# A change to a kernel

A Trainium2 kernel in raw Bass for eight cores. Each change is traced through the code before it is run; then its result is given, and at the end why.

## The inputs

From the reference program:

~~~python
D_MODEL = 1024
BATCH = 8
SEQ = 2048
DEPTH = 2
CTX_LEN = 256
GRID_W = 64
INNER = D_MODEL
HEAD_DIM = 64
A_WIDTH = INNER // 2
B_WIDTH = INNER - A_WIDTH
B_HEADS = B_WIDTH // HEAD_DIM
B_KV_HEADS = B_HEADS // 4
KV_WIDTH = B_KV_HEADS * HEAD_DIM
CONV_WIDTH = 31
Q_BLOCK = 128
ROPE_THETA = 10000.0
C_WIDTH = INNER // 2
C_GROUPS = 4
C_GROUP_DIM = C_WIDTH // C_GROUPS
D_WIDTH = INNER - C_WIDTH
D_HEADS = D_WIDTH // HEAD_DIM
NA_ROWS = 8
NA_COLS = 16
EPS = 1e-6
NEG_INF = -1e30
N_AB = (DEPTH + 1) // 2
N_CD = DEPTH // 2
AB_Q_OFF = 2 * A_WIDTH
AB_K_OFF = AB_Q_OFF + B_WIDTH
AB_V_OFF = AB_K_OFF + KV_WIDTH
AB_Z_OFF = AB_V_OFF + KV_WIDTH
AB_IN = AB_Z_OFF + INNER
CD_Q_OFF = C_WIDTH
CD_K_OFF = CD_Q_OFF + D_WIDTH
CD_V_OFF = CD_K_OFF + D_WIDTH
CD_Z_OFF = CD_V_OFF + D_WIDTH
CD_IN = CD_Z_OFF + INNER
def setup_inputs(seed: int = 0) -> dict:
    key = jax.random.key(seed)
    ks = iter(jax.random.split(key, 32))
    nrm = lambda shape, s: jax.random.normal(next(ks), shape, jnp.float32) * s
    gain = lambda shape: 1.0 + nrm(shape, 0.05)
    return {
        "x": nrm((BATCH, SEQ, D_MODEL), 1.0),
        "c": nrm((BATCH, D_MODEL), 1.0),
        "ctx": nrm((BATCH, CTX_LEN, D_MODEL), 1.0),
        "c_ctx": nrm((D_MODEL,), 1.0),
        "ab_w_ada": nrm((N_AB, D_MODEL, 3 * D_MODEL), 0.5 * D_MODEL ** -0.5),
        "ab_b_ada": nrm((N_AB, 3 * D_MODEL), 0.01),
        "ab_norm_g": gain((N_AB, D_MODEL)),
        "ab_w_in": nrm((N_AB, D_MODEL, AB_IN), D_MODEL ** -0.5),
        "ab_conv_w": nrm((N_AB, CONV_WIDTH, A_WIDTH), CONV_WIDTH ** -0.5),
        "ab_conv_b": nrm((N_AB, A_WIDTH), 0.01),
        "ab_ln_g": gain((N_AB, A_WIDTH)),
        "ab_ln_b": nrm((N_AB, A_WIDTH), 0.01),
        "ab_q_norm_g": gain((N_AB, HEAD_DIM)),
        "ab_k_norm_g": gain((N_AB, HEAD_DIM)),
        "ab_w_out": nrm((N_AB, INNER, D_MODEL), INNER ** -0.5),
        "cd_w_ada": nrm((N_CD, D_MODEL, 3 * D_MODEL), 0.5 * D_MODEL ** -0.5),
        "cd_b_ada": nrm((N_CD, 3 * D_MODEL), 0.01),
        "cd_norm_g": gain((N_CD, D_MODEL)),
        "cd_w_in": nrm((N_CD, D_MODEL, CD_IN), D_MODEL ** -0.5),
        "cd_w_fourier": nrm((N_CD, C_GROUPS, C_GROUP_DIM, C_GROUP_DIM), C_GROUP_DIM ** -0.5),
        "cd_rpb": nrm((N_CD, D_HEADS, 2 * NA_ROWS - 1, 2 * NA_COLS - 1), 0.1),
        "cd_w_out": nrm((N_CD, INNER, D_MODEL), INNER ** -0.5),
        "final_norm_g": gain((D_MODEL,)),
    }
~~~

## The kernel

This version passes the check below. Parts that the changes do not touch are left out, as marked.

~~~python
import numpy as np
from contextlib import ExitStack
import ml_dtypes
import concourse.bass as bass
import concourse.mybir as mybir
from concourse.bass_utils import run_bass_kernel_spmd
F32 = mybir.dt.float32
BF16 = mybir.dt.bfloat16
AF = mybir.ActivationFunctionType
ALU = mybir.AluOpType
AX = mybir.AxisListType
D = 1024
S = 2048
LC = 256
T = S + LC
NT = 18
NTL = 16
KC = 8
EPS = 1e-6
AB_IN = 2816
CD_IN = 3072
NEG = -30000.0
NPE = 15
BLOCKS = [(0, 512), (512, 512), (1024, 512), (1536, 512), (2048, 256)]
OB5 = [(0, 512), (512, 512), (1024, 512), (1536, 512), (2048, 271)]
KB = [(0, 4), (4, 4), (8, 4), (12, 4), (16, 2)]
class Arena:
# ... lines 28 to 33 left out
    def alloc(self, free_shape, dtype):
        n = int(np.prod(free_shape))
        sz = 4 if dtype == F32 else 2
        self.off = (self.off + 63) // 64 * 64
        nb = n * sz
        assert self.off + nb <= self.n, (self.off, nb, self.n)
        v = self.t[:, self.off // 2:(self.off + nb) // 2]
        self.off += nb
        if dtype == F32:
            v = v.bitcast(F32)
        if len(free_shape) == 2:
            v = v.rearrange("p (a b) -> p a b", a=free_shape[0])
        elif len(free_shape) == 3:
            v = v.rearrange("p (a b c) -> p a b c", a=free_shape[0], b=free_shape[1])
        return v
class Own:
    def __init__(self, sem):
        self.sem = sem
        self.n = 0
    def __call__(self, ins):
        ins.then_inc(self.sem, 1)
        self.n += 1
        return self.n
V_L = [dict(bada=16, g=40), dict(bada=60, g=84)]
V_CB, V_LNG, V_LNB = 48, 52, 56
# ... lines 59 to 100 stand in the diff
    def din(name, shape, dt=F32):
        return nc.dram_tensor(name, list(shape), dt, kind="ExternalInput").ap()
    def sb(name, shape, dt):
# ... lines 104 to 110 stand in the diff
    vecs = din("vecs", [NV, 128])
    ident_d = din("ident", [128, 128])
    rope_d = din("rope", [128, NT * 128])
    gqk_d = din("gqk", [2, 64])
    conv_w_d = din("conv_w", [31, 512])
    w_ada_d = [din("w_ada0", [D, 3072]), din("w_ada1", [D, 3072])]
    b_gate_d = [din("b_gate0", [D]), din("b_gate1", [D])]
    w_in_d = [din("w_in0", [D, AB_IN]), din("w_in1", [D, CD_IN])]
    w_out_d = [din("w_out0", [D, D]), din("w_out1", [D, D])]
    w_four_d = din("w_four", [4, 128, 128])
# ... lines 121 to 123 left out
    bm_d = din("bm", [128, 4, 2 * NP * 128])
    fg_d = din("final_g", [D])
    xs1 = nc.dram_tensor("xs1", [T, D], F32, kind="Internal").ap()
    out_d = nc.dram_tensor("out", [S, D], F32, kind="ExternalOutput").ap()
    HT = sb("HT", [128, KC, T], BF16)
    YT = sb("YT", [128, KC, T], BF16)
    W0 = sb("W0", [128, KC, 1024], BF16)
    W1 = sb("W1", [128, KC, 512], BF16)
# ... lines 132 to 134 left out
    MOD = sb("MOD", [128, 4, KC], F32)
    ident32 = sb("ident32", [128, 128], F32)
    identb = sb("identb", [128, 128], BF16)
# ... lines 138 to 145 left out
    SCB = sb("SCB", [128, KC, 2], BF16)
    CCSC = sb("CCSC", [128, 256], BF16)
    WC = sb("WC", [128, 4, 128], BF16)
    AR_BYTES = 88 * 1024
    ARt = sb("ARENA", [128, AR_BYTES // 2], BF16)
    AR = Arena(ARt, AR_BYTES)
    PSt = [stack.enter_context(nc.psum_tensor(f"PS{i}", [128, 1024], F32)) for i in range(4)]
    def bank(i):
        return PSt[i // 2][:, (i % 2) * 512:(i % 2 + 1) * 512]
    def bankb(i):
        return bank(i).bitcast(BF16)
    s_bar = sem("phase_ends")
# ... lines 158 to 166 stand in the diff
    def phase_end(e, name):
        k = phase_no.get(name, 0) + 1
        phase_no[name] = k
        e.drain().then_inc(s_bar, 1)
        e.wait_ge(s_bar, 5 * k)
    def wload(pool, Wt, s, src, c0, n, d0=0):
        pool.dma_start(out=Wt[:, :, d0:d0 + n],
                       in_=src.rearrange("(k q) n -> q k n", q=128)[:, :, c0:c0 + n]).then_inc(s, 16)
    d_id, d_gqk, d_vl, d_cwl, d_c16 = sem("ident_landed"), sem("gqk_landed"), sem("vecs_landed"), sem("convw_landed"), sem("ccsc_wc_landed")
# ... lines 176 to 197 left out
    def dve_setup(dve):
        dve.memset(ONESM[:], 1.0 / 512.0).then_inc(su_dve, 1)
        dve.wait_ge(d_id, 16)
        dve.tensor_copy(identb[:], ident32[:]).then_inc(su_dve, 1)
# ... lines 202 to 208 left out
    def act_setup(act):
        act.wait_ge(su_dve, 3)
        act.activation(SC32[:], VT[:, 0:16], AF.Silu).then_inc(su_act, 1)
# ... lines 212 to 219 left out
    def pool_adaln(pool, l):
        for blk in range(6):
            if blk >= 2:
                pool.wait_ge(ad_pe, AD_N * l + blk - 1)
            Wt, s = (W0, d_w0) if blk % 2 == 0 else (W1, d_w1)
            wload(pool, Wt, s, w_ada_d[l], blk * 512, 512)
    def pe_adaln(pe, l):
        for blk in range(6):
            if blk % 2 == 0:
                Wt = W0
                pe.wait_ge(d_w0, w0_at[f'ada{l}_{blk}'])
            else:
                Wt = W1
                pe.wait_ge(d_w1, w1_at[f'ada{l}_{blk}'])
            if blk < 4:
                for jj in range(4):
                    j = blk * 4 + jj
                    for k in range(KC):
                        m = pe.matmul(bank(2)[:, j * 2:j * 2 + 2], Wt[:, k, jj * 128:(jj + 1) * 128], SCB[:, k, :],
                                      start=(k == 0), stop=(k == KC - 1))
                m.then_inc(ad_pe, 1)
            else:
                if blk == 4:
                    pe.wait_ge(ad_scr, l + 1)
                for wsel in range(2):
                    if blk == 5:
                        pe.wait_ge(ad_dve, 4 * l + wsel + 1)
                    for k in range(KC):
                        m = pe.matmul(bank(3 + wsel), SCR[:, wsel * 8 + k, :], Wt[:, k, 0:512],
                                      start=(k == 0), stop=(k == KC - 1))
                    m.then_inc(ad_pe, 1)
    def dve_adaln(dve, l):
        vb, vg = V_L[l]['bada'], V_L[l]['g']
        dve.tensor_copy(SCR, SC32[:, 0:16].unsqueeze(2).broadcast_to([128, 16, 128])).then_inc(ad_scr, 1)
        dve.wait_ge(d_bg, 16 * (l + 1))
        for half in range(2):
            for wsel in range(2):
                dve.wait_ge(ad_pe, AD_N * l + 4 + 2 * half + wsel + 1)
                sl = slice(half * 512, (half + 1) * 512)
                dve.tensor_tensor(GATE[:, wsel, sl], bank(3 + wsel), BG[:, sl], op=ALU.add).then_inc(ad_dve, 1)
        pm = bank(2)[:, 0:32].rearrange("p (j w) -> p j w", w=2)
        for wsel in range(2):
            o_dve(dve.tensor_tensor(MOD[:, 2 * wsel, :], pm[:, 0:8, wsel], VT[:, vb:vb + 8], op=ALU.add))
            k = o_dve(dve.tensor_tensor(MOD[:, 2 * wsel + 1, :], pm[:, 8:16, wsel], VT[:, vb + 8:vb + 16], op=ALU.add))
            dve.wait_ge(o_dve.sem, k)
            o_dve(dve.scalar_tensor_tensor(MOD[:, 2 * wsel + 1, :], MOD[:, 2 * wsel + 1, :], 1.0, VT[:, vg:vg + 8],
                                           op0=ALU.add, op1=ALU.mult))
# ... lines 267 to 273 left out
    for ph, n, m in (('norm0', NT, 2), ('out0', NT, 3), ('norm1', NT, 2), ('out1', NTL, 3)):
# ... lines 275 to 277 left out
    def xsrc(l, t):
        if l == 0:
            return x[t * 128:(t + 1) * 128, :] if t < NTL else ctx[(t - NTL) * 128:(t - NTL + 1) * 128, :]
# ... lines 281 to 287 left out
    def act_norm(act, l):
# ... lines 289 to 294 left out
        for t in range(NT):
# ... lines 296 to 299 left out
            for c in range(4):
                i = act.activation(HT[:, c, t * 128:(t + 1) * 128], bank((t % 2) * 2)[:, c * 128:(c + 1) * 128], AF.Identity,
                                   scale=MOD[:, 2 * wsel + 1, c:c + 1], bias=MOD[:, 2 * wsel, c:c + 1])
# ... lines 303 to 307 left out
    def dve_norm(dve, l):
        def scale_x(t):
            dve.wait_ge(nm_sq, NT * l + t + 1)
            dve.tensor_scalar(MSQ[:, t:t + 1], SS[:, t:t + 1], 1.0 / D, EPS, op0=ALU.mult, op1=ALU.add).then_inc(nm_msq, 1)
# ... lines 312 to 314 left out
            dve.tensor_scalar(XH[t % 2], XT[t % 2][:], RS[:, t:t + 1], None, op0=ALU.mult).then_inc(nm_xh, 1)
# ... lines 316 to 345 left out
    ND = 31 - NPE
    def pool_conv(pool):
# ... lines 348 to 352 left out
        for cc in range(4):
            if cc >= 2:
                pool.wait_ge(cv_tap, 5 * (cc - 1))
            pool.tensor_tensor(DGs[cc % 2], identb[:].unsqueeze(1).broadcast_to([128, NPE, 128]),
                               CW[:, cc, 0:NPE].unsqueeze(2).broadcast_to([128, NPE, 128]), op=ALU.mult).then_inc(cv_dg, 1)
            for bi, (b0, bn) in enumerate(BLOCKS):
# ... lines 359 to 365 left out
                pool.tensor_tensor(GLUs[cc % 2][:, pos:pos + bn], AVs[n % 2][:, 0:bn], SIGs[n % 2][:, 0:bn],
                                   op=ALU.mult).then_inc(cv_glu, 1)
# ... lines 368 to 370 left out
    def pe_conv(pe):
        n = 0
        for cc in range(4):
            for bi, (b0, bn) in enumerate(BLOCKS):
                if n == 0:
                    pe.wait_ge(d_w0, w0_at['conv'])
# ... lines 377 to 403 left out
    def act_conv(act):
        def castout(c):
            act.wait_ge(cv_dve, c + 1)
            act.activation(YT[:, c, 0:S], ACCs[c % 2][:, 0:S], AF.Copy)
            act.activation(YT[:, c, S:T], ACCs[c % 2][:, 2063:2319], AF.Copy).then_inc(cv_cast, 1)
# ... lines 409 to 469 left out
    AR.off = attn_mark
# ... lines 471 to 484 left out
    def nr_args(name):
        if name[0] == 'k':
            b = int(name[1:])
            t0, nt = KB[b]
# ... lines 489 to 495 left out
    def act_nr(act, name):
        t0, nt, hpt, src, dst, gsel, cq, sq = nr_args(name)
# ... lines 498 to 503 left out
    def pool_nr(pool, name):
        t0, nt, hpt, src, dst, gsel, cq, sq = nr_args(name)
# ... lines 506 to 508 left out
    def dve_nr(dve, name):
        t0, nt, hpt, src, dst, gsel, cq, sq = nr_args(name)
# ... lines 511 to 516 left out
        dve.tensor_scalar(SSQ[:, 0:nh], SSQ[:, 0:nh], 1.0 / 64, EPS, op0=ALU.mult, op1=ALU.add).then_inc(nr_ms, 1)
# ... lines 518 to 521 left out
        dve.tensor_tensor(qn4, src.rearrange("p t (h d) -> p t h d", h=hpt),
                          SSQ[:, 0:nh].rearrange("p (t h) -> p t h", t=nt).unsqueeze(3).broadcast_to([128, nt, hpt, 64]),
                          op=ALU.mult).then_inc(nr_rd, 1)
# ... lines 525 to 548 left out
        dve.tensor_tensor(dst[:, :, :, :, 1], ta, tb, op=ALU.add).then_inc(nr_done, 1)
# ... lines 550 to 556 left out
    def pe_kv(pe, b):
        t0, nt = KB[b]
# ... lines 559 to 566 left out
    def act_kv(act, b):
        t0, nt = KB[b]
# ... lines 569 to 578 left out
        act.activation(KRs[b % 2][:, 0:nt, :, 64:128], KRs[b % 2][:, 0:nt, :, 0:64], AF.Copy).then_inc(kv_dup, 1)
    def pe_kt(pe, b):
        t0, nt = KB[b]
# ... lines 582 to 591 left out
    def act_kt(act, b):
        t0, nt = KB[b]
        act.wait_ge(kb_pe, b + 1)
        act.activation(KT2[:, :, t0 * 128:(t0 + nt) * 128], bankb(7)[:, 0:2 * nt * 128].rearrange("p (h n) -> p h n", h=2),
                       AF.Copy).then_inc(kb_act, 1)
# ... lines 597 to 605 left out
    def dve_qt(dve, t, qs, bsel):
        qab = QABs[bsel]
        src3 = bankb(7)[:, 0:512].rearrange("p (a n) -> p a n", a=4)
        dve.wait_ge(pb_pe, t + 1)
        o_dve(dve.tensor_copy(qab[0:64, :, 0, qs * 128:(qs + 1) * 128], src3[0:64]))
        dve.tensor_copy(qab[64:128, :, 1, qs * 128:(qs + 1) * 128], src3[64:128]).then_inc(pb_dve, 1)
    def act_ln_stats(act, b):
        b0, bn = BLOCKS[b]
# ... lines 614 to 625 left out
        act.activation(MNs[b % 2][:, 0:bn], bank(0)[:, 0:bn], AF.Copy).then_inc(ln_mn, 1)
        act.wait_ge(ln_ve, b + 1)
        act.activation(VEs[b % 2][:, 0:bn], VEs[b % 2][:, 0:bn], AF.Sqrt).then_inc(ln_sd, 1)
    def pe_ln_stats(pe, b):
        b0, bn = BLOCKS[b]
# ... lines 631 to 641 left out
    def dve_ln_stats(dve, b):
        b0, bn = BLOCKS[b]
# ... lines 644 to 646 left out
        dve.scalar_tensor_tensor(VE[:, 0:bn], bank(1)[:, 0:bn], EPS, M2[:, 0:bn], op0=ALU.add, op1=ALU.subtract).then_inc(ln_ve, 1)
        dve.wait_ge(ln_sd, b + 1)
        dve.reciprocal(VE[:, 0:bn], VE[:, 0:bn]).then_inc(ln_rstd, 1)
    def pe_ln_z(pe, b):
        b0, bn = BLOCKS[b]
# ... lines 652 to 659 left out
    def act_ln_z(act, b):
        b0, bn = BLOCKS[b]
        for cc in range(4):
# ... lines 663 to 666 left out
            act.activation(SZs[b % 2][:, cc, 0:bn], bank(2 + u % 2)[:, 0:bn], AF.Silu).then_inc(lz_act, 1)
    def dve_ln_out(dve, b):
        b0, bn = BLOCKS[b]
        for cc in range(4):
# ... lines 671 to 679 left out
            dve.tensor_tensor(T1[:, 0:bn], T1[:, 0:bn], VEs[b % 2][:, 0:bn], op=ALU.mult).then_inc(lp_t, 1)
            dve.wait_ge(lp_si, u + 1)
            dve.wait_ge(lz_act, u + 1)
            dve.tensor_tensor(YT[:, cc, b0:b0 + bn], T1[:, 0:bn], SZs[b % 2][:, cc, 0:bn], op=ALU.mult).then_inc(lp_y, 1)
    def act_ln_out(act, b):
        b0, bn = BLOCKS[b]
# ... lines 686 to 697 left out
    def pe_prep(pe):
        pe.wait_ge(d_w1, w1_at['convz'])
        pe_ln_stats(pe, 0)
        pe_ln_z(pe, 0)
        pe.wait_ge(d_w0, w0_at['qkv'])
# ... lines 703 to 744 left out
    for b, (q0, qn) in enumerate(BLOCKS):
# ... lines 746 to 756 left out
    def pe_attn(pe):
        def qk(n):
            b, pr, kt, first, last = steps[n]
            qn = BLOCKS[b][1]
            if n == first_of[b] and b > 0:
                pe.wait_ge(pb_dve, BLOCKS[b][0] // 128 + qn // 128)
# ... lines 763 to 769 left out
        for n, (b, pr, kt, first, last) in enumerate(steps):
# ... lines 771 to 785 left out
            pe.matmul(bank(5)[:, 0:qn], VA3[:, kt, kv, 64:192], PTs[n % 3][:, 1, 0:qn], start=first, stop=last).then_inc(aq_pv, 1)
# ... lines 787 to 789 left out
        pe.wait_ge(d_w1, w1_at['attnz'])
# ... lines 791 to 801 left out
    def act_attn(act):
        unit = 0
        for n, (b, pr, kt, first, last) in enumerate(steps):
# ... lines 805 to 811 left out
            act.activation(PTs[n % 3][:, :, 0:qn], PSt[n % 2][:, :].rearrange("p (a n) -> p a n", a=2)[:, :, 0:qn],
                           AF.Exp).then_inc(aq_ex, 1)
            if last:
# ... lines 815 to 818 left out
                act.activation(OB[:, 0:qn], bank(5)[:, 0:qn], AF.Copy).then_inc(aq_o, 1)
# ... lines 820 to 822 left out
        for j in range(4):
            for (b0, bn) in BLOCKS:
# ... lines 825 to 829 left out
                act.activation(SZ2[n % 2][:, 0:bn], bank(6 + n % 2)[:, 0:bn], AF.Silu).then_inc(az_act, 1)
                n += 1
    def dve_attn(dve):
        unit = 0
        for n, (b, pr, kt, first, last) in enumerate(steps):
            q0, qn = BLOCKS[b]
# ... lines 836 to 844 left out
            if last:
# ... lines 846 to 850 left out
                dve.tensor_tensor(YT[64:128, 4 + pr, q0:q0 + qn], OB[64:128, 0:qn], RR[64:128, 0:qn], op=ALU.mult).then_inc(aq_y, 1)
# ... lines 852 to 855 left out
        for j in range(4):
            for (b0, bn) in BLOCKS:
                dve.wait_ge(az_act, n + 1)
                dve.tensor_tensor(YT[:, 4 + j, b0:b0 + bn], YT[:, 4 + j, b0:b0 + bn], SZ2[n % 2][:, 0:bn], op=ALU.mult).then_inc(az_y, 1)
# ... lines 860 to 874 left out
    def sp_out(sp, l):
        last = l == 1
# ... lines 877 to 908 left out
    def pe_out(pe, l):
        ntile = NTL if l == 1 else NT
        pe.wait_ge(d_w0, w0_at[f'out{l}'])
# ... lines 912 to 919 left out
    def dve_out(dve, l):
        last = l == 1
        ntile = NTL if last else NT
        def tail(t):
            dve.wait_ge(po_sq, t + 1)
            dve.tensor_scalar(MSQ[:, t:t + 1], SS[:, t:t + 1], 1.0 / D, EPS, op0=ALU.mult, op1=ALU.add).then_inc(po_ms, 1)
# ... lines 926 to 928 left out
            dve.scalar_tensor_tensor(XN[t % 4], XN[t % 4], RS[:, t:t + 1], FG, op0=ALU.mult, op1=ALU.mult).then_inc(po_y, 1)
        for t in range(ntile):
# ... lines 931 to 934 left out
            for half in range(2):
# ... lines 936 to 938 left out
                dve.tensor_tensor(OTMP[:, sl], bank(2 * (t % 2) + half), GATE[:, wsel, sl], op=ALU.mult).then_inc(po_t, 1)
                dve.wait_ge(po_t, u + 1)
                dve.tensor_tensor(XN[t % 4][:, sl], OTMP[:, sl], XT3[t % 3][:, sl], op=ALU.add).then_inc(po_xn, 1)
# ... lines 942 to 978 left out
        for kb in range(2):
# ... lines 980 to 992 left out
    def pe_four(pe):
        pe.wait_ge(d_w0, w0_at['four'])
        for t in range(NTL):
            if t >= 2:
                pe.wait_ge(ff_act, t - 1)
            for k in range(KC):
                m = pe.matmul(bank(t % 2), HT[:, k, t * 128:(t + 1) * 128], W0[:, k, 0:512], start=(k == 0), stop=(k == KC - 1))
            m.then_inc(ff_pe, 1)
        pe.wait_ge(d_c16, 32)
        pe.wait_ge(d_w1, w1_at['fourz'])
        n = 0
        for kb in range(2):
            for trig in range(2):
                u = 2 * kb + trig
                for half in range(2):
                    pe.wait_ge(d_db[n % 2], 16 * (n // 2 + 1))
                    if half == 0:
                        pe.wait_ge(ff_act, NTL)
# ... lines 1011 to 1019 left out
            mt0, mn = mirror(kb)
            for g in range(4):
                v = 4 * kb + g
                if g == 0:
                    pe.wait_ge(fd_a, 4 * (kb + 1))
                    pe.wait_ge(fd_d, 4 * (kb + 1))
# ... lines 1026 to 1034 left out
                pe_zproj(pe, g, kb * 512, 512, 4)
                pe_zproj(pe, g, mt0, mn, 5)
        pe.wait_ge(d_nyq, 16)
        for g in range(4):
            for lc in range(NTL):
                m = pe.matmul(bank(0)[:, g * 2:g * 2 + 2], Fm[:, lc, g * 128:(g + 1) * 128], NYQ, start=(lc == 0), stop=(lc == NTL - 1))
# ... lines 1041 to 1051 left out
    def act_four(act):
        for t in range(NTL):
            act.wait_ge(ff_pe, t + 1)
            act.activation(Fm[:, t, :], bank(t % 2), AF.Copy).then_inc(ff_act, 1)
        n = 0
        for kb in range(2):
            for trig in range(2):
                u = 2 * kb + trig
                act.wait_ge(fdb_pe, 2 * (u + 1))
                if kb == 1:
                    act.wait_ge(fc_pe, 4)
                for g in (0, 2):
                    act.activation(PQ[:, trig, g, :], bank(g), AF.Copy).then_inc(fd_a, 1)
            mt0, mn = mirror(kb)
            for g in range(4):
                v = 4 * kb + g
# ... lines 1068 to 1070 left out
                act.activation(UB, bank(4), AF.Copy).then_inc(fc_u, 1)
# ... lines 1072 to 1074 left out
                act.activation(SZa[:, 0:512], bank(4), AF.Silu).then_inc(fz_act, 1)
                act.wait_ge(fz_pe, 2 * v + 2)
                act.activation(SZb[:, 0:mn], bank(5)[:, 0:mn], AF.Silu).then_inc(fz_act, 1)
        act.wait_ge(fn_pe, 1)
        act.activation(PN, bank(0)[:, 0:8].rearrange("p (g n) -> p g n", g=4), AF.Copy).then_inc(fn_act, 1)
        for g in range(4):
            act.wait_ge(fn_pe, 2 * g + 2)
            act.activation(FRN, bank(1)[:, 0:2], AF.Copy).then_inc(fn_act, 1)
# ... lines 1083 to 1085 left out
            act.activation(SZN, bank(3)[:, 0:2], AF.Silu).then_inc(fz_act, 1)
    def dve_four(dve):
        for kb in range(2):
            for trig in range(2):
                u = 2 * kb + trig
                dve.wait_ge(fdb_pe, 2 * (u + 1))
                if kb == 1:
# ... lines 1093 to 1095 left out
            for g in range(4):
                v = 4 * kb + g
                b0 = kb * 512
# ... lines 1099 to 1101 left out
                dve.tensor_tensor(FRa, UB, bank(5), op=ALU.add).then_inc(fc_fr, 1)
                dve.tensor_tensor(FRb, UB, bank(5), op=ALU.subtract).then_inc(fc_fr, 1)
                dve.wait_ge(fw_pe, v + 1)
                dve.wait_ge(fz_act, 2 * v + 1)
                dve.tensor_tensor(YT[:, g, b0:b0 + 512], bank(6), SZa, op=ALU.mult).then_inc(fy, 1)
                dve.wait_ge(fz_act, 2 * v + 2)
                if kb == 0:
                    dve.tensor_tensor(YT[:, g, 2047:1536:-1], bank(7)[:, 1:512], SZb[:, 510::-1], op=ALU.mult).then_inc(fy, 1)
                else:
                    dve.tensor_tensor(YT[:, g, 1536:1024:-1], bank(7)[:, 0:512], SZb[:, 511::-1], op=ALU.mult).then_inc(fy, 1)
        for g in range(4):
            dve.wait_ge(fn_pe, 2 * g + 3)
# ... lines 1114 to 1303 stand in the diff
            sp_setup(sp)
            phase_end(sp, 'sp')
            sp_adaln(sp, 0)
            phase_end(sp, 'sp')
            sp_norm(sp, 0)
            phase_end(sp, 'sp')
            phase_end(sp, 'sp')
            sp_prep(sp)
            phase_end(sp, 'sp')
            phase_end(sp, 'sp')
# ... lines 1314 to 1324 left out
        def _(pe):
# ... lines 1326 to 1349 left out
        def _(act):
# ... lines 1351 to 1372 left out
        def _(dve):
# ... lines 1374 to 1397 left out
        def _(pool):
# ... lines 1399 to 1450 left out
def _bm_tables(rpb, plist):
    NP = len(plist)
# ... lines 1453 to 1458 left out
    for pi, key in enumerate(plist):
        n = 0
        for qr in range(2):
            for kr in range(2):
                ok, dr = key[n]
# ... lines 1464 to 1471 left out
_CACHE = {}
def kernel(x, c, ctx, c_ctx, ab_w_ada, ab_b_ada, ab_norm_g, ab_w_in, ab_conv_w, ab_conv_b,
# ... lines 1474 to 1479 left out
    nc, plist = _CACHE['nc']
# ... lines 1481 to 1507 left out
~~~

## The check

Each version is built for the chip and then run in the instruction-level simulator with its race detector on. The run must end, and the outputs must be finite and agree with the reference within bounds. A version can fail by a data race, a semaphore race, a deadlock, NaN or inf, wrong values, a read of memory that it has not written, or a refusal by the build. The simulator fills memory that was never written with NaN and refuses most reads of bytes that still belong to an earlier tile.

## Change 1, to the kernel above

~~~diff
--- before.py
+++ after.py
@@ -59,42 +59,41 @@
 NV = 92
 def na_patterns():
     rows = 32
-    pats = {}
-    plist = []
-    tiles = []
-    for i in range(16):
-        js = []
+    def seen(i, j):
+        key = []
+        for qr in range(2):
+            r = 2 * i + qr
+            rs = min(max(r - 4, 0), rows - 8)
+            for kr in range(2):
+                R = 2 * j + kr
+                key.append((True, R - r + 7) if rs <= R < rs + 8 else (False, -1))
+        return tuple(key)
+    def any_seen(i, j):
+        return any(ok for ok, _ in seen(i, j))
+    table = [seen(0, 3), seen(0, 2), seen(8, 9), seen(8, 8), seen(8, 7), seen(8, 6),
+             seen(8, 10), seen(8, 9), seen(8, 8), seen(8, 7), seen(15, 13), seen(15, 12)]
+    packs = []
+    for G in range(4):
+        pieces = []
         for j in range(16):
-            key = []
-            anyv = False
-            for qr in range(2):
-                r = 2 * i + qr
-                rs = min(max(r - 4, 0), rows - 8)
-                for kr in range(2):
-                    R = 2 * j + kr
-                    ok = rs <= R < rs + 8
-                    anyv |= ok
-                    key.append((ok, R - r + 7 if ok else -1))
-            if not anyv:
-                continue
-            key = tuple(key)
-            if key not in pats:
-                pats[key] = len(plist)
-                plist.append(key)
-            js.append((j, pats[key]))
-        tiles.append(js)
-    order = [8, 7, 4, 0, 1, 2, 3, 5, 4, 0, 1, 6]
-    tiles2 = []
-    for js in tiles:
-        seq = [pt for _, pt in js]
-        s0 = None
-        for st in range(len(order) - len(seq) + 1):
-            if order[st:st + len(seq)] == seq:
-                s0 = st
-                break
-        assert s0 is not None, seq
-        tiles2.append([(j, s0 + n) for n, (j, _) in enumerate(js)])
-    return [plist[o] for o in order], tiles2
+            tiles = [i for i in range(4 * G, 4 * G + 4) if any_seen(i, j)]
+            if tiles:
+                want = [seen(i, j) for i in tiles]
+                s0 = [a for a in range(len(table)) if table[a:a + len(want)] == want][0]
+                pieces.append((j, tiles[0], len(tiles), s0))
+        pieces.sort(key=lambda pc: -pc[2])
+        bins = []
+        for pc in pieces:
+            for bn in bins:
+                if sum(x[2] for x in bn) + pc[2] <= 4:
+                    bn.append(pc)
+                    break
+            else:
+                bins.append([pc])
+        ctx = [[(16, 4 * G, 4, 0, 0)], [(17, 4 * G, 4, 0, 0)]]
+        packs.append(ctx + [[(j, i0, n, s0, sum(x[2] for x in bn[:c])) for c, (j, i0, n, s0) in enumerate(bn)] for bn in bins])
+    assert len({len(pk) for pk in packs}) == 1
+    return table, packs
 def build():
     nc = bass.Bass("TRN2", target_bir_lowering=False)
     stack = ExitStack()
@@ -104,7 +103,7 @@
         return stack.enter_context(nc.sbuf_tensor(name, list(shape), dt))
     def sem(name):
         return stack.enter_context(nc.semaphore(name))
-    plist, na_tiles = na_patterns()
+    plist, na_packs = na_patterns()
     NP = len(plist)
     x = din("x", [S, D])
     ctx = din("ctx", [LC, D])
@@ -158,9 +157,8 @@
     o_act, o_dve, o_pool = Own(sem("act_own")), Own(sem("dve_own")), Own(sem("pool_own"))
     d_w0, d_w1 = sem("w0_landed"), sem("w1_landed")
     W0_LOADS = ['ada0_0', 'ada0_2', 'ada0_4', 'conv', 'qkv', 'out0', 'ada1_0', 'ada1_2', 'ada1_4', 'four',
-                'na_v', 'na1_q', 'na1_k', 'na1_z', 'na3_q', 'na3_k', 'na3_z', 'out1']
-    W1_LOADS = ['ada0_1', 'ada0_3', 'ada0_5', 'convz', 'attnz', 'ada1_1', 'ada1_3', 'ada1_5', 'fourz',
-                'na0_q', 'na0_k', 'na0_z', 'na2_q', 'na2_k', 'na2_z']
+                'na_v', 'out1']
+    W1_LOADS = ['ada0_1', 'ada0_3', 'ada0_5', 'convz', 'attnz', 'ada1_1', 'ada1_3', 'ada1_5', 'fourz']
     w0_at = {n: 16 * (i + 1) for i, n in enumerate(W0_LOADS)}
     w1_at = {n: 16 * (i + 1) for i, n in enumerate(W1_LOADS)}
     phase_no = {}
@@ -1114,190 +1112,238 @@
             dve.wait_ge(fz_act, 16 + g + 1)
             dve.tensor_tensor(YT[:, g, 1024:1025], bank(2)[:, 0:1], SZN[:, 0:1], op=ALU.mult).then_inc(fn_y, 1)
     d_eb = [sem("bias0_landed"), sem("bias1_landed")]
+    d_nw = [sem(f"na_weights{hg}_landed") for hg in range(4)]
     nz, nv_pe, nv_a, nv_d = sem("na_zeroed"), sem("na_v_projected"), sem("na_v_by_act"), sem("na_v_by_dve")
-    nk_pe, nk_act, nb_ex = sem("na_qk_projected"), sem("na_qk_copied"), sem("na_bias_exp")
-    ns_pe, ne_a, ne_m, np_pe = sem("na_scores"), sem("na_exp"), sem("na_biased"), sem("na_pv")
-    no_r, no_y, no_t, no_c = sem("na_recip"), sem("na_yb"), sem("na_transposed"), sem("na_yt")
-    ng_pe, ng_a, ng_y = sem("na_gate_projected"), sem("na_gate_silu"), sem("na_gate_applied")
+    nf_pe, nk_a, nq_d, nt_a, nz_d = (sem("na_projected"), sem("na_k_copied"), sem("na_q_copied"), sem("na_gate_tanh"),
+                                     sem("na_gate_ready"))
+    nb_ex, ns_pe, ne_a, ne_m, np_pe = sem("na_bias_exp"), sem("na_scores"), sem("na_exp"), sem("na_biased"), sem("na_pv")
+    no_a, no_d, no_r, no_g, no_n = sem("na_o_by_act"), sem("na_o_by_dve"), sem("na_recip"), sem("na_gate_divided"), sem("na_y")
     AR.reset()
-    VA = AR.alloc([NT, 8, 65], BF16)
-    KN = AR.alloc([T], BF16)
-    QB = AR.alloc([NTL, 2, 128], BF16)
-    EBGs = [AR.alloc([2, NP, 128], BF16)]
-    PT = [AR.alloc([7, 2, 128], BF16), AR.alloc([7, 2, 128], BF16)]
-    YB = AR.alloc([128], BF16)
-    RINV = AR.alloc([2], F32)
-    NSZ = AR.alloc([512], F32)
-    EBGs.append(AR.alloc([2, NP, 128], BF16))
-    def Jof(i):
-        return na_tiles[i] + [(16, None), (17, None)]
-    def nW(hg):
-        return (W1, d_w1, w1_at) if hg % 2 == 0 else (W0, d_w0, w0_at)
+    VA = AR.alloc([NT, 4, 192], BF16)
+    KNs = [AR.alloc([T], BF16), AR.alloc([T], BF16)]
+    QBs = [AR.alloc([S], BF16), AR.alloc([S], BF16)]
+    EBGs = [AR.alloc([2, NP, 128], BF16), AR.alloc([2, NP, 128], BF16)]
+    PT = [AR.alloc([2, 512], BF16) for _ in range(3)]
+    NSZ = [AR.alloc([512], F32), AR.alloc([512], F32)]
+    NTH = AR.alloc([512], F32)
+    NO = AR.alloc([512], F32)
+    ND = AR.alloc([512], F32)
+    STEPS = []
+    for hg in range(4):
+        for G in range(4):
+            for p, pack in enumerate(na_packs[G]):
+                STEPS.append((hg, G, p, pack))
+    PER_HG = len(STEPS) // 4
+    LASTP = len(na_packs[0]) - 1
+    biased = {}
+    for n, (hg, G, p, pack) in enumerate(STEPS):
+        if p >= 2:
+            biased[n] = len(biased) + 1
+    FILLS = [('k', 0, b) for b in range(5)] + [('q', 0, b) for b in range(4)]
+    fill_at = {}
+    for hg in range(4):
+        beside = [('k', b) for b in range(5)] + [('q', b) for b in range(4)]
+        for G in range(4):
+            n0 = hg * PER_HG + G * (LASTP + 1)
+            fill_at[n0 + 1] = len(FILLS)
+            FILLS.append(('z', hg, G))
+            if hg < 3:
+                for sp_, _ in zip((3, 4, 6) if G == 0 else (3, 5), range(3)):
+                    kind, b = beside.pop(0)
+                    fill_at[n0 + sp_] = len(FILLS)
+                    FILLS.append((kind, hg + 1, b))
+    def nth_of(f):
+        return len([1 for g in FILLS[:f] if g[0] == FILLS[f][0]]) + 1
+    def W_of(hg):
+        return (W1, 0) if hg % 2 == 0 else (W0, 512 if hg == 1 else 0)
     def pool_na(pool):
         wload(pool, W0, d_w0, w_in_d[1], 1536, 512)
-        pool.memset(QB, 0.0).then_inc(nz, 1)
         for hg in range(4):
-            Wn, s, _ = nW(hg)
-            if hg == 1:
+            Wn, c0 = W_of(hg)
+            sw = d_nw[hg]
+            if hg == 2:
+                pool.wait_ge(nf_pe, fill_at[3 * (LASTP + 1) + 1] + 1)
+            if hg == 3:
                 pool.wait_ge(nv_pe, NT)
+            wload(pool, Wn, sw, w_in_d[1], 512 + hg * 128, 128, c0)
+            wload(pool, Wn, sw, w_in_d[1], 1024 + hg * 128, 128, c0 + 128)
+            wload(pool, Wn, sw, w_in_d[1], 2560 + hg * 128, 128, c0 + 256)
             if hg >= 2:
-                pool.wait_ge(ng_pe, 4 * (hg - 1))
-            wload(pool, Wn, s, w_in_d[1], 512 + hg * 128, 128, 0)
-            wload(pool, Wn, s, w_in_d[1], 1024 + hg * 128, 128, 128)
-            wload(pool, Wn, s, w_in_d[1], 2560 + hg * 128, 128, 256)
-            if hg >= 2:
-                pool.wait_ge(ne_m, NTL * (hg - 1))
+                pool.wait_ge(ne_m, biased[PER_HG * (hg - 1) - 1])
             pool.dma_start(out=EBGs[hg % 2], in_=bm_d[:, hg, :].rearrange("p (h a q) -> p h a q", h=2, q=128)).then_inc(d_eb[hg % 2], 16)
     def pe_na(pe):
         pe.wait_ge(d_w0, w0_at['na_v'])
         for t in range(NT):
-            if t >= 2:
+            if t >= 4:
                 if t % 2 == 0:
-                    pe.wait_ge(nv_a, t // 2)
+                    pe.wait_ge(nv_a, t // 2 - 1)
                 else:
-                    pe.wait_ge(nv_d, t // 2)
+                    pe.wait_ge(nv_d, t // 2 - 1)
             for k in range(KC):
-                m = pe.matmul(bank(6 + t % 2), HT[:, k, t * 128:(t + 1) * 128], W0[:, k, 0:512], start=(k == 0), stop=(k == KC - 1))
+                m = pe.matmul(bank(4 + t % 4), HT[:, k, t * 128:(t + 1) * 128], W0[:, k, 0:512], start=(k == 0), stop=(k == KC - 1))
             m.then_inc(nv_pe, 1)
-        def scores(hg, i):
-            u = NTL * hg + i
-            if u > 0:
-                pe.wait_ge(ne_a, u)
-            for idx, (j, pat) in enumerate(Jof(i)):
-                m = pe.matmul(bank(idx // 2)[:, (idx % 2) * 256:(idx % 2 + 1) * 256], KN[:, j * 128:(j + 1) * 128], QB[:, i, :, :],
-                              start=True, stop=True)
+        def fill(f):
+            kind, hg, b = FILLS[f]
+            Wn, c0 = W_of(hg)
+            if (kind, b) == ('k', 0):
+                pe.wait_ge(d_nw[hg], 48)
+            if f == 0:
+                pe.wait_ge(nv_a, 9)
+            elif f == 1:
+                pe.wait_ge(nv_d, 9)
+            elif FILLS[f - 2][0] == 'k':
+                pe.wait_ge(nk_a, nth_of(f - 2))
+            elif FILLS[f - 2][0] == 'q':
+                pe.wait_ge(nq_d, nth_of(f - 2))
+            else:
+                pe.wait_ge(nz_d, nth_of(f - 2))
+            w0 = c0 + {'q': 0, 'k': 128, 'z': 256}[kind]
+            t0, tn = BLOCKS[b]
+            for k in range(KC):
+                m = pe.matmul(bank(6 + f % 2)[:, 0:tn], Wn[:, k, w0:w0 + 128], HT[:, k, t0:t0 + tn], start=(k == 0), stop=(k == KC - 1))
+            m.then_inc(nf_pe, 1)
+        def scores(n):
+            hg, G, p, pack = STEPS[n]
+            if n % PER_HG == 0:
+                pe.wait_ge(nk_a, 5 * (hg + 1))
+                pe.wait_ge(nq_d, 4 * (hg + 1))
+            if n >= 2:
+                pe.wait_ge(ne_a, n - 1)
+            for (j, i0, ni, s0, o) in pack:
+                for h in range(2):
+                    m = pe.matmul(PSt[n % 2][:, h * 512 + o * 128:h * 512 + (o + ni) * 128], KNs[hg % 2][64 * h:64 * (h + 1), j * 128:(j + 1) * 128],
+                                  QBs[hg % 2][64 * h:64 * (h + 1), i0 * 128:(i0 + ni) * 128], start=True, stop=True)
             m.then_inc(ns_pe, 1)
-        def yb_transpose(hg, i):
-            u = NTL * hg + i
-            pe.wait_ge(no_y, u + 1)
-            if i > 0:
-                pe.wait_ge(no_c, u)
-            pe.transpose(bankb(6)[:, 0:128], YB, identb[:]).then_inc(no_t, 1)
-        n = 0
-        for hg in range(4):
-            Wn, s, at = nW(hg)
-            pe.wait_ge(s, at[f'na{hg}_z'])
-            for b, (b0, bn) in enumerate(BLOCKS + BLOCKS[:4]):
-                w0 = 128 if b < 5 else 0
-                if hg == 0 and b < 2:
-                    if b == 0:
-                        pe.wait_ge(nv_a, 9)
-                    else:
-                        pe.wait_ge(nv_d, 9)
-                elif b < 2:
-                    pe.wait_ge(ng_a, 4 * hg - 1 + b)
-                elif b == 5:
-                    pe.wait_ge(nk_act, 9 * hg + 5)
-                elif b != 6:
-                    pe.wait_ge(nk_act, 9 * hg + b - 1)
-                for k in range(KC):
-                    m = pe.matmul(bank(6 + (b if b < 5 else b - 5) % 2)[:, 0:bn], Wn[:, k, w0:w0 + 128], HT[:, k, b0:b0 + bn],
-                                  start=(k == 0), stop=(k == KC - 1))
-                m.then_inc(nk_pe, 1)
-            pe.wait_ge(nk_act, 9 * hg + 9)
-            scores(hg, 0)
-            for i in range(NTL):
-                u = NTL * hg + i
-                if i + 1 < NTL:
-                    scores(hg, i + 1)
-                if i > 0:
-                    yb_transpose(hg, i - 1)
-                pe.wait_ge(ne_m, u + 1)
-                pob = 4 + i % 2
-                if u >= 2:
-                    pe.wait_ge(no_y, u - 1)
-                J = Jof(i)
+        def values(n):
+            hg, G, p, pack = STEPS[n]
+            u = 4 * hg + G
+            if p == 0 and u > 0:
+                pe.wait_ge(no_a, u)
+                pe.wait_ge(no_d, u)
+            if p >= 2:
+                pe.wait_ge(ne_m, biased[n])
+            else:
+                pe.wait_ge(ne_a, n + 1)
+            for c, (j, i0, ni, s0, o) in enumerate(pack):
+                q0 = (i0 - 4 * G) * 128
+                last = p == LASTP and c == len(pack) - 1
                 for h in range(2):
-                    for idx, (j, pat) in enumerate(J):
-                        m = pe.matmul(bank(pob)[:, h * 65:(h + 1) * 65], PT[i % 2][:, idx, h, :], VA[:, j, 2 * hg + h, :],
-                                      start=(idx == 0), stop=(idx == len(J) - 1))
-                m.then_inc(np_pe, 1)
-            yb_transpose(hg, NTL - 1)
-            for kb in range(4):
-                if kb == 0:
-                    pe.wait_ge(no_c, NTL * (hg + 1))
-                if kb >= 2:
-                    pe.wait_ge(ng_a, 4 * hg + kb - 1)
-                for k in range(KC):
-                    m = pe.matmul(bank(6 + kb % 2), Wn[:, k, 256:384], HT[:, k, kb * 512:(kb + 1) * 512], start=(k == 0), stop=(k == KC - 1))
-                m.then_inc(ng_pe, 1)
+                    m = pe.matmul(bank(4 + h)[:, q0:q0 + ni * 128], VA[:, j, hg, 64 * h:64 * h + 128], PT[n % 3][:, h, o * 128:(o + ni) * 128],
+                                  start=(p == 0), stop=last, skip_group_check=True)
+            m.then_inc(np_pe, 1)
+        for f in range(9):
+            fill(f)
+        scores(0)
+        for n in range(len(STEPS)):
+            if n + 1 < len(STEPS):
+                scores(n + 1)
+            if n in fill_at:
+                fill(fill_at[n])
+            if n >= 1:
+                values(n - 1)
+        values(len(STEPS) - 1)
     def act_na(act):
         for t in range(0, NT, 2):
             if t == 0:
-                act.wait_ge(nz, 2)
+                act.wait_ge(nz, 1)
             act.wait_ge(nv_pe, t + 1)
-            act.activation(VA[:, t, :, 0:64], bank(6).rearrange("p (h d) -> p h d", h=8), AF.Copy).then_inc(nv_a, 1)
-        for hg in range(4):
-            EBG = EBGs[hg % 2]
+            act.activation(VA[:, t].rearrange("p a (c d) -> p a c d", d=64)[:, :, 0:3:2, :],
+                           bank(4 + t % 4).rearrange("p (a c d) -> p a c d", a=4, c=2), AF.Copy).then_inc(nv_a, 1)
+        def bias_exp(hg):
             act.wait_ge(d_eb[hg % 2], 16 * (hg // 2 + 1))
-            act.activation(EBG, EBG, AF.Exp).then_inc(nb_ex, 1)
-            for b, (b0, bn) in enumerate(BLOCKS):
-                act.wait_ge(nk_pe, 9 * hg + b + 1)
-                act.activation(KN[:, b0:b0 + bn], bank(6 + b % 2)[:, 0:bn], AF.Copy).then_inc(nk_act, 1)
-            for b, (b0, bn) in enumerate(BLOCKS[:4]):
-                act.wait_ge(nk_pe, 9 * hg + 5 + b + 1)
-                src3 = bank(6 + b % 2).rearrange("p (t n) -> p t n", t=4)
-                t0 = b0 // 128
-                act.activation(QB[0:64, t0:t0 + 4, 0, :], src3[0:64], AF.Copy, scale=0.125)
-                act.activation(QB[64:128, t0:t0 + 4, 1, :], src3[64:128], AF.Copy, scale=0.125).then_inc(nk_act, 1)
-            for i in range(NTL):
-                u = NTL * hg + i
-                nj = len(Jof(i))
-                n0 = min(nj, 4)
-                act.wait_ge(ns_pe, u + 1)
-                if u >= 2:
-                    act.wait_ge(np_pe, u - 1)
-                e = act.activation(PT[i % 2][:, 0:n0], PSt[0][:, 0:n0 * 256].rearrange("p (j h q) -> p j h q", h=2, q=128), AF.Exp)
-                if nj > 4:
-                    e = act.activation(PT[i % 2][:, 4:nj], PSt[1][:, 0:(nj - 4) * 256].rearrange("p (j h q) -> p j h q", h=2, q=128), AF.Exp)
-                e.then_inc(ne_a, 1)
-            for kb in range(4):
-                act.wait_ge(ng_pe, 4 * hg + kb + 1)
-                if 4 * hg + kb > 0:
-                    act.wait_ge(ng_y, 4 * hg + kb)
-                act.activation(NSZ, bank(6 + kb % 2), AF.Silu).then_inc(ng_a, 1)
+            act.activation(EBGs[hg % 2], EBGs[hg % 2], AF.Exp).then_inc(nb_ex, 1)
+        def from_fill(f):
+            kind, hg, b = FILLS[f]
+            t0, tn = BLOCKS[b]
+            if kind == 'k':
+                act.wait_ge(nf_pe, f + 1)
+                if hg >= 2:
+                    act.wait_ge(ns_pe, PER_HG * (hg - 1))
+                act.activation(KNs[hg % 2][:, t0:t0 + tn], bank(6 + f % 2)[:, 0:tn], AF.Copy).then_inc(nk_a, 1)
+            elif kind == 'z':
+                act.wait_ge(nf_pe, f + 1)
+                if nth_of(f) > 1:
+                    act.wait_ge(nz_d, nth_of(f) - 1)
+                act.activation(NTH, bank(6 + f % 2), AF.Tanh, scale=0.5).then_inc(nt_a, 1)
+        def from_unit(u):
+            act.wait_ge(np_pe, (LASTP + 1) * (u + 1))
+            if u > 0:
+                act.wait_ge(no_n, u)
+            act.activation(NO[0:64], bank(4)[0:64], AF.Copy)
+            act.activation(ND[0:64], bank(4)[64:128], AF.Copy).then_inc(no_a, 1)
+        bias_exp(0)
+        for f in range(9):
+            from_fill(f)
+        for n, (hg, G, p, pack) in enumerate(STEPS):
+            used = 128 * sum(piece[2] for piece in pack)
+            act.wait_ge(ns_pe, n + 1)
+            if n >= 3:
+                act.wait_ge(np_pe, n - 2)
+            act.activation(PT[n % 3][:, :, 0:used], PSt[n % 2][:, :].rearrange("p (h q) -> p h q", h=2)[:, :, 0:used],
+                           AF.Exp).then_inc(ne_a, 1)
+            if n - 1 in fill_at:
+                from_fill(fill_at[n - 1])
+            if n >= 2 and STEPS[n - 2][2] == LASTP:
+                from_unit(4 * STEPS[n - 2][0] + STEPS[n - 2][1])
+            if hg < 3 and G == 2 and p == 2:
+                bias_exp(hg + 1)
+        from_unit(15)
     def dve_na(dve):
-        dve.memset(VA, 1.0).then_inc(nz, 1)
-        dve.wait_ge(nz, 2)
+        dve.memset(VA, 2.0).then_inc(nz, 1)
+        dve.wait_ge(nz, 1)
         for t in range(1, NT, 2):
             dve.wait_ge(nv_pe, t + 1)
-            dve.tensor_copy(VA[:, t, :, 0:64], bank(7).rearrange("p (h d) -> p h d", h=8)).then_inc(nv_d, 1)
-        def normalise(hg, i):
-            u = NTL * hg + i
-            po3 = bank(4 + i % 2)[:, 0:130].rearrange("p (h d) -> p h d", h=2)
-            dve.wait_ge(np_pe, u + 1)
-            dve.reciprocal(RINV, po3[:, :, 64]).then_inc(no_r, 1)
+            dve.tensor_copy(VA[:, t].rearrange("p a (c d) -> p a c d", d=64)[:, :, 0:3:2, :],
+                            bank(4 + t % 4).rearrange("p (a c d) -> p a c d", a=4, c=2)).then_inc(nv_d, 1)
+        def from_fill(f):
+            kind, hg, b = FILLS[f]
+            t0, tn = BLOCKS[b]
+            if kind == 'q':
+                dve.wait_ge(nf_pe, f + 1)
+                if hg >= 2:
+                    dve.wait_ge(ns_pe, PER_HG * (hg - 1))
+                dve.tensor_scalar(QBs[hg % 2][:, t0:t0 + tn], bank(6 + f % 2)[:, 0:tn], 0.125, None, op0=ALU.mult).then_inc(nq_d, 1)
+            elif kind == 'z':
+                dve.wait_ge(nt_a, nth_of(f))
+                if nth_of(f) > 2:
+                    dve.wait_ge(no_n, nth_of(f) - 2)
+                dve.scalar_tensor_tensor(NSZ[(nth_of(f) - 1) % 2], NTH, 1.0, bank(6 + f % 2), op0=ALU.add, op1=ALU.mult).then_inc(nz_d, 1)
+        def divide(u):
+            dve.wait_ge(np_pe, (LASTP + 1) * (u + 1))
+            if u > 0:
+                dve.wait_ge(no_n, u)
+            dve.tensor_copy(ND[64:128], bank(5)[0:64])
+            dve.tensor_copy(NO[64:128], bank(5)[64:128]).then_inc(no_d, 1)
+            dve.wait_ge(no_d, u + 1)
+            dve.wait_ge(no_a, u + 1)
+            dve.reciprocal(ND, ND).then_inc(no_r, 1)
+        def finish(u):
+            hg, G = u // 4, u % 4
             dve.wait_ge(no_r, u + 1)
-            if u > 0:
-                dve.wait_ge(no_t, u)
-            dve.tensor_tensor(YB.rearrange("p (h d) -> p h d", h=2), po3[:, :, 0:64], RINV.unsqueeze(2).broadcast_to([128, 2, 64]),
-                              op=ALU.mult).then_inc(no_y, 1)
-        def to_yt(hg, i):
-            dve.wait_ge(no_t, NTL * hg + i + 1)
-            dve.tensor_copy(YT[:, 4 + hg, i * 128:(i + 1) * 128], bankb(6)[:, 0:128]).then_inc(no_c, 1)
-        for hg in range(4):
-            EBv = EBGs[hg % 2].rearrange("p h a q -> p a h q")
-            for i in range(NTL):
-                u = NTL * hg + i
-                if i > 0:
-                    normalise(hg, i - 1)
-                J = Jof(i)
-                nl = len(J) - 2
-                s0 = J[0][1]
-                if i == 0:
-                    dve.wait_ge(nb_ex, hg + 1)
-                dve.wait_ge(ne_a, u + 1)
-                dve.tensor_tensor(PT[i % 2][:, 0:nl], PT[i % 2][:, 0:nl], EBv[:, s0:s0 + nl], op=ALU.mult).then_inc(ne_m, 1)
-                if i > 0:
-                    to_yt(hg, i - 1)
-            normalise(hg, NTL - 1)
-            to_yt(hg, NTL - 1)
-            for kb in range(4):
-                b0 = kb * 512
-                dve.wait_ge(ng_a, 4 * hg + kb + 1)
-                if kb == 0:
-                    dve.wait_ge(no_c, NTL * (hg + 1))
-                dve.tensor_tensor(YT[:, 4 + hg, b0:b0 + 512], YT[:, 4 + hg, b0:b0 + 512], NSZ, op=ALU.mult).then_inc(ng_y, 1)
+            dve.wait_ge(nz_d, u + 1)
+            dve.tensor_tensor(NSZ[u % 2], NSZ[u % 2], ND, op=ALU.mult).then_inc(no_g, 1)
+            dve.wait_ge(no_g, u + 1)
+            dve.tensor_tensor(YT[:, 4 + hg, G * 512:(G + 1) * 512], NO, NSZ[u % 2], op=ALU.mult).then_inc(no_n, 1)
+        for f in range(9):
+            from_fill(f)
+        for n, (hg, G, p, pack) in enumerate(STEPS):
+            if n % PER_HG == 2:
+                dve.wait_ge(nb_ex, hg + 1)
+            if p >= 2:
+                dve.wait_ge(ne_a, n + 1)
+                EB = EBGs[hg % 2].rearrange("p h a q -> p h (a q)")
+                for (j, i0, ni, s0, o) in pack:
+                    m = dve.tensor_tensor(PT[n % 3][:, :, o * 128:(o + ni) * 128], PT[n % 3][:, :, o * 128:(o + ni) * 128],
+                                          EB[:, :, s0 * 128:(s0 + ni) * 128], op=ALU.mult)
+                m.then_inc(ne_m, 1)
+            if n - 1 in fill_at:
+                from_fill(fill_at[n - 1])
+            if n >= 2 and STEPS[n - 2][2] == LASTP:
+                divide(4 * STEPS[n - 2][0] + STEPS[n - 2][1])
+            if n >= 3 and STEPS[n - 3][2] == LASTP:
+                finish(4 * STEPS[n - 3][0] + STEPS[n - 3][1])
+        divide(15)
+        finish(15)
     with nc.Block() as block:
         @block.sync
         def _(sp):
~~~

### Trace

1. The hunks, in order.
- `na_patterns` now returns a 12-entry `table` and, per group `G` of four query tiles, `packs` of pieces `(j, i0, n, s0, o)`.
- `plist, na_packs` replaces `plist, na_tiles`.
- `W0_LOADS` and `W1_LOADS` lose the `na0..na3` entries.
- New semaphores: `d_nw[4]`, `nf_pe`, `nk_a`, `nq_d`, `nt_a`, `nz_d`, `no_a`, `no_d`, `no_g`, `no_n`.
- New arena tiles: `VA`, `KNs`, `QBs`, `EBGs`, three `PT`, two `NSZ`, `NTH`, `NO`, `ND`.
- New build-scope tables: `STEPS`, `biased`, `FILLS`, `fill_at`.
- `pool_na`, `pe_na`, `act_na` and `dve_na` are rewritten. Scores use banks 0-3, outputs 4-5, fills 6-7, V projection 4-7.

2. Does every column match the table? Let Fo be the fully seen pattern at offset o = j-i, and I±2 the partial ones. The table is F3,F2,F1,F0,F-1,I-2,I2,F1,F0,F-1,F-2,F-3.
G=0: j=0 is F0,F-1,I-2 (s0=3); j=1 s0=2; j=2 s0=1; j=3 s0=0; j=4 is I2,F1 (6); j=5 is I2 (6).
G=1: j=2..9 have sizes 1,2,3,4,4,3,2,1; j=6 is I2,F1,F0,F-1 (6).
G=3: j=12 is F0..F-3 (8), j=13 is 7, j=14 is 6.
Bins: G=0 sizes 4,4,4,3,2,1 give 5; G=1 and G=2 give 4,4,3+1,3+1,2+2 = 5; G=3 gives 5. With two context packs each has 7, so the assert holds, `LASTP`=6, `PER_HG`=28, 112 steps. `NP` stays 12, so the `bm` shape is unchanged.

3. Load counts. `w0_at['na_v']` stays 176 and `out1` becomes 192; `pool_na` puts only the V load on `d_w0`. Each `d_nw[hg]` gets three DMAs and `pe.wait_ge(d_nw[hg], 48)` needs all three, the full increment the Trainium skill's DMA page requires. The call that loads `out1` is left out.

4. Weight slots. V reads W0 columns 0:512; hg 1 uses W0 512:896; hg 0 uses W1 0:384. hg 2 overwrites W1 after `fill_at[22]+1`, the fill of the last hg 0 gate. hg 3 overwrites W0 0:384 after `nv_pe` = 18. Closed. The bias reload for hg 2 waits `biased[27]`, the last use in hg 0.

5. V projection. t=4 waits `nv_a` 1, which evacuated t=0 from bank 4; t=5 waits `nv_d` 1, for bank 5; t=17 waits `nv_d` 7, which covers t=13 in bank 5. Fill 0 waits `nv_a` 9 and fill 1 `nv_d` 9, so all of `VA` is written before any `values`. The memset to 2.0 precedes both writers through `nz`.

6. Operand meaning. `VA` is V, 2.0, V per pair. h=0 reads 0:128: bank 4 has the numerator in rows 0:64 and twice the sum in 64:128. h=1 reads 64:192: bank 5 has them swapped. ACT and DVE copy these into matching rows of `NO` and `ND`. The gate (1+tanh(z/2))·z is twice silu(z), so the twos cancel.

7. Scores. The two heads start at partitions 0 and 64, so they are different row tiles; they write different banks (`h * 512`), so the PSUM page's row-tile collision does not arise. Pieces fill columns 0:used, and exp reads exactly those. Output accumulation: p=0 covers all 512 columns with `start`; later pieces accumulate.

8. Slots. `scores(n)` waits `ne_a` n-1, so exp n-2 has left that PSt. Exp n waits `np_pe` n-2, so values n-3 has left `PT[n%3]`; n=3 needs values(0). DVE multiplies after `ne_a` n+1, and `values(n)` for p≥2 waits its `ne_m`.

9. Is there a cycle at a unit boundary? Take u=0. At n=8 PE issues scores(9) (needs exp 7), fill 8, then values(7), which waits `no_a` 1 and `no_d` 1. ACT at n=8 needs scores(8), issued at n=7, and `np_pe` 6, then `from_unit(0)` needs `np_pe` 7, given by values(6) at PE n=7. DVE `divide(0)` needs the same. It closes. At n=27, scores(28) waits `nq_d` 8; the last q fill is at n=26 and DVE takes it in its n=27 trip, after exp 27, whose scores were issued at PE n=26. Last unit: `divide(15)` and `finish(15)` follow the loop, and ACT's `from_unit(15)` too.

10. Shared scratch. `NO` and `ND` are rewritten after `no_n` u. `reciprocal(ND, ND)` waits `no_d` and `no_a`; `finish` waits `no_r` and `no_g`. `NSZ` for unit u waits `no_n` u-1, the finish of u-2. Gate fill banks are reused after `nz_d`, which follows ACT's read via `nt_a`. `KNs` and `QBs` for hg 2 wait `ns_pe` 28. All closed.

11. Arena: 27648 + 9216 + 8192 + 12288 + 6144 + 4096 + 6144 = 73728 bytes, under 90112.

12. Are the new names free? The changed lines add, in `build`, `ND = AR.alloc([512], F32)`. The kernel already has, in the same function's scope, `ND = 31 - NPE`, which is 16, immediately before `def pool_conv`. The conv functions are closures called from the engine blocks at the end of `build`, after the arena assignment. Python looks up a free variable at call time, so any conv closure naming `ND` now gets a [128, 512] float32 access pattern, not 16.

13. Who reads the integer? With `NPE` = 15 taps on PE (`CW[:, cc, 0:NPE]`), the remaining 16 taps belong to another engine, and `ND` counts exactly those. The body that runs them is in the left-out lines 409 to 469, so the read itself is not visible. A constant placed directly ahead of the conv functions has no printed use elsewhere. If it is read as `range(ND)` or in a semaphore count, Python raises a type error while the program is built. If nothing reads it late, the collision is harmless.

14. Weighing. The attention rewrite closes on slots, counts, banks and boundary order; its riskiest new access, the reuse of banks 4 and 5 by `values` at p=0, is closed by `pe.wait_ge(no_a, u)` and `pe.wait_ge(no_d, u)`. What stays open is the rebinding of `ND`: the printed lines establish it, and its effect would come on every schedule, before any simulation. The forecast is a stop in the build when the convolution code uses `ND`, with a real remaining chance that no late reader exists.

Verdict before the run: the build refuses it (chance of passing: 36 in 100).

### Result

The version passed the check.

## Why change 1 passed

A near version failed with a semaphore race:

~~~text
SemaphoreRace: PE (I-5479) waits for semaphore $104 w0_landed >= 176, which can be met by Pool (I-12319) (incremented it to 176) and also by Pool (I-12326) (incremented it to 224): on hardware the wait may pass after either.
~~~

From that version to this one:

~~~diff
--- before.py
+++ after.py
@@ -158,7 +158,6 @@
     d_w0, d_w1 = sem("w0_landed"), sem("w1_landed")
     W0_LOADS = ['ada0_0', 'ada0_2', 'ada0_4', 'conv', 'qkv', 'out0', 'ada1_0', 'ada1_2', 'ada1_4', 'four',
-                'na_v', 'na1_q', 'na1_k', 'na1_z', 'na3_q', 'na3_k', 'na3_z', 'out1']
-    W1_LOADS = ['ada0_1', 'ada0_3', 'ada0_5', 'convz', 'attnz', 'ada1_1', 'ada1_3', 'ada1_5', 'fourz',
-                'na0_q', 'na0_k', 'na0_z', 'na2_q', 'na2_k', 'na2_z']
+                'na_v', 'out1']
+    W1_LOADS = ['ada0_1', 'ada0_3', 'ada0_5', 'convz', 'attnz', 'ada1_1', 'ada1_3', 'ada1_5', 'fourz']
     w0_at = {n: 16 * (i + 1) for i, n in enumerate(W0_LOADS)}
     w1_at = {n: 16 * (i + 1) for i, n in enumerate(W1_LOADS)}
@@ -1114,4 +1113,5 @@
             dve.tensor_tensor(YT[:, g, 1024:1025], bank(2)[:, 0:1], SZN[:, 0:1], op=ALU.mult).then_inc(fn_y, 1)
     d_eb = [sem("bias0_landed"), sem("bias1_landed")]
+    d_nw = [sem(f"na_weights{hg}_landed") for hg in range(4)]
     nz, nv_pe, nv_a, nv_d = sem("na_zeroed"), sem("na_v_projected"), sem("na_v_by_act"), sem("na_v_by_dve")
     nf_pe, nk_a, nq_d, nt_a, nz_d = (sem("na_projected"), sem("na_k_copied"), sem("na_q_copied"), sem("na_gate_tanh"),
@@ -1156,9 +1156,10 @@
         return len([1 for g in FILLS[:f] if g[0] == FILLS[f][0]]) + 1
     def W_of(hg):
-        return (W1, 0, d_w1, w1_at[f'na{hg}_z']) if hg % 2 == 0 else (W0, 512 if hg == 1 else 0, d_w0, w0_at[f'na{hg}_z'])
+        return (W1, 0) if hg % 2 == 0 else (W0, 512 if hg == 1 else 0)
     def pool_na(pool):
         wload(pool, W0, d_w0, w_in_d[1], 1536, 512)
         for hg in range(4):
-            Wn, c0, sw, _ = W_of(hg)
+            Wn, c0 = W_of(hg)
+            sw = d_nw[hg]
             if hg == 2:
                 pool.wait_ge(nf_pe, fill_at[3 * (LASTP + 1) + 1] + 1)
@@ -1184,7 +1185,7 @@
         def fill(f):
             kind, hg, b = FILLS[f]
-            Wn, c0, sw, at = W_of(hg)
-            if f == 0 or (kind, b) == ('k', 0):
-                pe.wait_ge(sw, at)
+            Wn, c0 = W_of(hg)
+            if (kind, b) == ('k', 0):
+                pe.wait_ge(d_nw[hg], 48)
             if f == 0:
                 pe.wait_ge(nv_a, 9)
~~~

The easiest break is the wait for the V weights. `pool_na` starts `wload(pool, W0, d_w0, ...)`, then, with no wait in between for hg 1, three loads into W0 columns 512 to 895. PE waits `pe.wait_ge(d_w0, w0_at['na_v'])`, which is 176.

The near version put those three on `d_w0` too, so they ran on to 192, 208 and 224. The message names PE waiting for `w0_landed >= 176` and two Pool increments, to 176 and to 224. In the removed `W0_LOADS` these are `na_v`, the V load, and `na1_z`, hg 1's gate load. The deciding rule, from the message and the Trainium skill's DMA page: DMAs in flight on one semaphore can fill each other's count, so 176 need not mean that V has landed.

Here `sw = d_nw[hg]` gives each group its own semaphore. Its one wait, 48, needs all three loads of 16, and on `d_w0` nothing of the group loads follows V. In the kernel before the change, `if hg == 1: pool.wait_ge(nv_pe, NT)` kept later W0 loads behind V. The change drops that wait for hg 1, which is sound for the bytes because the columns differ, but on a shared semaphore the count 176 then leaves hg 1's loads out and can be met with their help; separating the count, or giving the loads a wait until V had landed, cures that.

On a chip. No chip run of this version is shown, and a pass in the simulator leaves that open.

The trace in hindsight. Steps 13 and 14 went wrong. The rebinding `ND = AR.alloc([512], F32)` over `ND = 31 - NPE` is real and still stands in the passing version, but no printed line reads the integer. Step 13 took the constant's placement as evidence of a late read, and step 14 made that the forecast although step 13 had left it open. The run shows that the rebinding stops neither the build nor the check; which left-out lines use the integer, if any, is not shown.

Step 3 stood on the decisive place and was too quick. It noted that only V uses `d_w0`, but not that hg 1's loads are issued with no wait behind V, so that a shared semaphore would race; `if hg == 3: pool.wait_ge(nv_pe, NT)` beside the removed `if hg == 1` showed it.

Step 9 says "fill 8" at n=8, but `fill_at[8]` is an index into `FILLS`, the gate fill of group 1, not number 8. Its conclusion is unaffected.

To carry over. When a rewrite lets a DMA start earlier than the wait that used to hold it, check that it shares no semaphore with a still-pending DMA that someone waits for at a count that leaves the earlier-started DMA out. A name collision is a fault only if something reads the name after the rebinding and needs the old value; where no such read is printed, the question stays open.
